# A change to a kernel

A Trainium2 kernel in Tile. Each change is traced through the code before it is run; then its result is given, and at the end why.

## The inputs

From the reference program:

~~~python
D_MODEL = 1024
BATCH = 1
SEQ = 512
DEPTH = 2
GRID_W = 64
CTX_LEN = 256
EPS = 1e-6
F32 = jnp.float32
MIX_WIDTH = D_MODEL
GROUP_W = MIX_WIDTH // 4
A_WIDTH = GROUP_W
A_HD = 64
A_HEADS = A_WIDTH // A_HD
MLP_CHUNK = 128
B_WIDTH = GROUP_W
B_HD = 64
B_HEADS = B_WIDTH // B_HD
GATE_RANK = 16
GATE_TEMP = 16.0
GLA_CHUNK = 64
C_WIDTH = GROUP_W
S5_IN = 16
S5_GROUPS = C_WIDTH // S5_IN
S5_STATE = 64
DT_MIN = 1e-3
DT_MAX = 1e-1
D_WIDTH = GROUP_W
MLA_HEADS = 4
MLA_NOPE = 64
MLA_ROPE = 32
MLA_V = D_WIDTH // MLA_HEADS
MLA_Q_RANK = 224
MLA_KV_RANK = 96
ROPE_BASE = 10000.0
Q_BLOCK = 128
D_FF = 2816
CONV_W = 3
A_COLS = 2 * A_WIDTH
B_COLS = 4 * B_WIDTH + 2 * GATE_RANK
C_COLS = C_WIDTH
D_COLS = MLA_Q_RANK + MLA_KV_RANK + MLA_ROPE
IN_COLS = A_COLS + B_COLS + C_COLS + D_COLS
SPLITS = (A_COLS, A_COLS + B_COLS, A_COLS + B_COLS + C_COLS)
kernel_name = "hybrid_headgroup_diffusion_block"
~~~

The reference program's inputs, by name, type and shape:

~~~text
x: float32 [1, 512, 1024]
c: float32 [1, 1024]
ctx: float32 [1, 256, 1024]
c_ctx: float32 [1024]
w_mod: float32 [2, 1024, 6144]
b_mod: float32 [2, 6144]
g_pre_mix: float32 [2, 1024]
g_post_mix: float32 [2, 1024]
g_pre_ffn: float32 [2, 1024]
g_post_ffn: float32 [2, 1024]
w_in: float32 [2, 1024, 2176]
sgu_norm: float32 [2, 4, 64]
sgu_w: float32 [2, 4, 128, 128]
sgu_b: float32 [2, 4, 128]
gla_w_gate: float32 [2, 2, 16, 256]
gla_b_gate: float32 [2, 2, 256]
gla_norm: float32 [2, 4, 64]
s5_a_re: float32 [2, 2, 16, 64]
s5_a_im: float32 [2, 2, 16, 64]
s5_log_dt: float32 [2, 2, 16]
s5_b_re: float32 [2, 2, 16, 64, 16]
s5_b_im: float32 [2, 2, 16, 64, 16]
s5_c_re: float32 [2, 2, 16, 16, 64]
s5_c_im: float32 [2, 2, 16, 16, 64]
s5_d: float32 [2, 16, 16]
s5_w_glu: float32 [2, 256, 256]
s5_b_glu: float32 [2, 256]
mla_q_norm: float32 [2, 224]
mla_w_uq: float32 [2, 224, 384]
mla_kv_norm: float32 [2, 96]
mla_w_ukv: float32 [2, 96, 512]
w_out: float32 [2, 1024, 1024]
ffn_w_up: float32 [2, 1024, 5632]
ffn_conv_w: float32 [2, 3, 5632]
ffn_conv_b: float32 [2, 5632]
ffn_w_down: float32 [2, 2816, 1024]
~~~

## The kernel

This version passes the check below. Parts that the changes do not touch are left out, as marked.

~~~python
from contextlib import nullcontext
from types import SimpleNamespace
import numpy as np
import concourse.bass as bass
import concourse.tile as tile
from concourse import mybir
F32 = mybir.dt.float32
F32R = mybir.dt.float32r
I32 = mybir.dt.int32
U8 = mybir.dt.uint8
AF = mybir.ActivationFunctionType
ALU = mybir.AluOpType
AX = mybir.AxisListType
PSUM = bass.MemoryType.PSUM
L = 2
D = 1024
NX, NCX = 512, 256
T = NX + NCX
KT = D // 128
FF = 2816
MFF = FF // 128
EPS = 1e-6
CHUNKS = [6, 6, 6, 4]
NCH = T // 8
KDVE = 5
PB = 3
AHD = 0
AHO = 0
KORDER = [0, 5, 1, 2, 6, 3, 4, 7]
WIN_U = ["cq", "q", "k", "vb", "r", "c", "ck", "ua", "va"]
def _offsets(sizes):
    off, o = {}, 0
    for n, s in sizes:
        off[n] = (o, s)
        o += s
    return off, o
COLS, NCOLS = _offsets([
# ... lines 38 to 41 left out
SM, NSM = _offsets([
# ... lines 43 to 46 left out
CST, NCST = _offsets([("ident", 128), ("m2", 64), ("rope", 512), ("pk", 128)])
# ... lines 48 to 65 left out
WU, NW = w_units()
TAG_BUFS = {"pg": 2, "pb2": 1, "pb1": 2, "px2": 1, "pc1": 2, "pd2": 1, "pe2": 1, "pe1": 2, "pd1": 2, "pf": 6, "pn": 2, "pn4": 1, "pm": 3}
class Net:
    def __init__(self, tc, a):
        self.tc, self.nc, self.a = tc, tc.nc, a
        self.uid = 0
        self.nsplit, self.lo_pool = 0, True
        self.psd = {}
        self.gate = None
    def pool(self, name, bufs=1, space=None, side=None):
        kw = {} if space is None else {"space": space}
        if side:
            kw["side"] = side
        return self.tc.tile_pool(name=name, bufs=bufs, reuse_waits="tile", **kw)
    def t(self, pool, shape, tag, dt=F32, bufs=None):
        self.uid += 1
        bufs = bufs or TAG_BUFS.get(tag)
        kw = {} if bufs is None else {"bufs": bufs}
        return pool.tile(list(shape), dt, tag=tag, name=f"{tag}_{self.uid}", **kw)
    def col(self, l, name, j=0):
        o = COLS[name][0] + j
        return self.cols[l][:, o:o + 1]
    def load_sm(self, l, name, tile_ap, rows=(0, 128)):
        o, n = SM[name]
        self.nc.sync.dma_start(tile_ap, self.a["sm"][l, rows[0]:rows[1], o:o + n])
    def rsqrt(self, pool, src, n, scale, tag):
        nc = self.nc
        y = self.t(pool, [128, n], tag + "y")
        nc.vector.tensor_scalar(y[:], src, scale, EPS, op0=ALU.mult, op1=ALU.add)
        nc.gpsimd.tensor_tensor(y[:], y[:], self.mhalf[:, 0:1].to_broadcast([128, n]), op=ALU.pow)
        return y
    def bcast(self, out, colv):
        self.nc.tensor.matmul(out, colv.to_broadcast([128, 128]), self.ident, start=True, stop=True)
# ... lines 99 to 102 left out
        self.ident, self.m2 = cst[:, 0:128], cst[:, 128:192]
# ... lines 104 to 116 left out
    def load_w(self, l, key):
        o, nk, c = WU[key]
        raw = self.t(self.wp, [128, 2048], "raw", bufs=2)
        with self.behind(self.gate):
            self.nc.sync.dma_start(raw[:, :nk * c], self.a["w"][l, :, o:o + nk * c])
        return raw[:, :nk * c].rearrange("p (k c) -> p k c", k=nk)
    def split(self, src, n, ahead=0):
        with self.tc.high_priority(ahead) if ahead else nullcontext():
            return self.split_(src, n)
    def split_(self, src, n):
        nc = self.nc
        hi = self.t(self.wp, [128, 1024], "whi", F32R, bufs=3)
# ... lines 129 to 139 left out
    def mm3(self, out, pairs):
        n = len(pairs)
        for i, ((lh, ll), (rh, rl)) in enumerate(pairs):
            self.nc.tensor.matmul(out, lh, rh, start=i == 0, stop=False)
            self.nc.tensor.matmul(out, lh, rl, start=False, stop=False)
            self.nc.tensor.matmul(out, ll, rh, start=False, stop=i == n - 1)
    def gemm_fm(self, wv, nk, rhs, px, pc, groups):
        for g in groups:
            out = px[:, g * 256:(g + 1) * 256] if g < 2 else pc
            self.mm3(out, [((wv[0][:, k, :], wv[1][:, k, :]), rhs(k, g)) for k in range(nk)])
    def hrhs(self, k, g):
        return self.hh[g][:, k, :], self.hl[g][:, k, :]
    def mod_tile(self, l, m, after=None, pool1=False):
        nc = self.nc
        raw = self.t(self.wp, [128, D], "rawm", bufs=2)
        nc.sync.dma_start(raw[:], self.a["wmod"][l, m])
        with self.behind(after):
            self.mod_dot(l, raw[:], m, 0)
            if not pool1:
                self.mod_dot(l, raw[:], m, 1)
        if pool1:
            self.mod_dot_pool(l, raw[:], m, 1)
    def mod_tile_pool(self, l, m):
        raw, prod = (self.t(self.wp, [128, D], "rawm", bufs=2) for _ in range(2))
        with self.behind(self.gate):
            self.nc.sync.dma_start(raw[:], self.a["wmod"][l, m])
        for w, out in ((0, prod), (1, raw)):
            with self.behind(self.last_table):
                self.nc.gpsimd.tensor_tensor(out[:], raw[:], self.silu[:, w, :], op=ALU.mult)
            self.nc.scalar.activation(out[:], out[:], AF.Copy, accum_out=self.modacc[l][:, w, m:m + 1])
    def behind(self, after):
        return self.tc.issue_after(after.ins) if after is not None else nullcontext()
    def mod_dot(self, l, wt, m, w):
        junk = self.t(self.wp, [128, D], "junk", mybir.dt.bfloat16, bufs=1)
        self.nc.vector.scalar_tensor_tensor(junk[:], wt, 1.0, self.silu[:, w, :], op0=ALU.mult, op1=ALU.mult,
                                            accum_out=self.modacc[l][:, w, m:m + 1])
    def mod_dot_pool(self, l, wt, m, w):
        self.nc.gpsimd.tensor_tensor(wt, wt, self.silu[:, w, :], op=ALU.mult)
        self.nc.scalar.activation(wt, wt, AF.Copy, accum_out=self.modacc[l][:, w, m:m + 1])
    def mod_part(self, l, p, k0=0, k1=8, which=(0, 1)):
        nc = self.nc
        for w in which:
            v = self.modacc[l][:, w, p * 8 + k0:p * 8 + k1]
            nc.vector.tensor_tensor(v, v, self.cols[l][:, p * 8 + k0:p * 8 + k1], op=ALU.add)
            if p in (1, 4):
                g = COLS["gpm" if p == 1 else "gpf"][0]
                nc.vector.scalar_tensor_tensor(v, v, 1.0, self.cols[l][:, g + k0:g + k1], op0=ALU.add, op1=ALU.mult)
            if p in (2, 5):
                g = COLS["gqm" if p == 2 else "gqf"][0]
                nc.vector.tensor_tensor(v, v, self.cols[l][:, g + k0:g + k1], op=ALU.mult)
    def modc(self, l, part, k, g):
        return self.modacc[l][:, 1 if g == 2 else 0, part * 8 + k:part * 8 + k + 1]
    def feature_rstd(self, pool, psp, ptag, width, pv):
        nc = self.nc
        ps = self.t(psp, [128, width], ptag)
# ... lines 195 to 206 left out
    def pool_copy(self, pool, pb):
        sb = self.t(pool, [128, 256], "npb", bufs=2)
        self.nc.scalar.copy(sb[:], pb)
        return sb[:]
    def pre_norm(self, l, part, g, pv, pool, psp, ptag):
        self.modulate(l, part, g, pv, pool, self.feature_rstd(pool, psp, ptag, 512, pv))
    def modulate(self, l, part, g, pv, pool, pb):
# ... lines 214 to 216 left out
        for k in KORDER:
# ... lines 218 to 227 left out
            else:
                nc.vector.scalar_tensor_tensor(u[:], xk, sc, pb, op0=ALU.mult, op1=ALU.mult)
                nc.scalar.activation(hh, u[:], AF.Identity, bias=sh)
                nc.vector.scalar_tensor_tensor(hl, u[:], sh, hh.bitcast(F32), op0=ALU.add, op1=ALU.subtract)
    def new_h(self, g):
        self.hh[g] = self.t(self.hp, [128, KT, 256], f"hh{g}", F32R)
        self.hl[g] = self.t(self.hp, [128, KT, 256], f"hl{g}", F32R)
# ... lines 235 to 270 left out
        def tl(tag, shape=(128, n)):
            return self.t(p, shape, tag)
# ... lines 273 to 292 left out
        def at(ri, d, j, m=1):
            if d == 0:
                return pw[:, ri, 0, j:j + m, :]
            return pw[:, ri, 1, 8 - j - m + 1:8 - j + 1, :]
# ... lines 297 to 370 left out
            def ld(nm, tag):
                dst = tl(tag, (128, 16, 16))
                o = SM[nm][0] + d * 256
                with self.behind(self.gate):
                    nc.sync.dma_start(dst[:].rearrange("p a b -> p (a b)"), self.a["sm"][l, :, o:o + 256])
                return dst
# ... lines 377 to 402 left out
                def co(c):
                    return c[:, :, gs].rearrange("p j g -> p g j").unsqueeze(3).to_broadcast(sh)
# ... lines 405 to 422 left out
                def ce(c):
                    return c[:, d:d + 8, gs].rearrange("p j g -> p g j").unsqueeze(3).to_broadcast(sh2)
# ... lines 425 to 443 left out
    def mixer_c(self, l, uf, store, p, psp, p1, ctx_out):
# ... lines 445 to 447 left out
        tn = T if ctx_out else NX
# ... lines 449 to 455 left out
        U = self.t(p, [128, 16, NCH], "s5u")
# ... lines 457 to 462 left out
        V = self.t(p, [128, 1 + NCH, 32], "s5v")[:].rearrange("p k (r d g) -> p k r d g", r=2, d=2)
        nc.vector.memset(V[:, 0], 0.0)
        for d in range(2):
            for gh in range(2):
                E = self.t(p, [128, 8, 128], "s5e", bufs=2)
# ... lines 468 to 487 left out
        Q = self.t(p, [128, 2, 16, NCH], "s5a")[:].rearrange("p a b c -> p (a b c)")
        rev = lambda v: v.rearrange("p b (r c) -> p b r c", r=2)
        def step(src, dst, m, n):
            q = Q[:, :2 * n * 32].rearrange("p (j b c) -> p j b c", j=2, b=n)
            tt(q, lam[:, m - 1].unsqueeze(2).to_broadcast([128, 2, n, 32]),
               src.unsqueeze(1).to_broadcast([128, 2, n, 32]), op=ALU.mult)
            tt(dst, dst, q[:, 0], op=ALU.add)
            tt(rev(dst), rev(dst), rev(q[:, 1])[:, :, ::-1], op=ALU.add)
# ... lines 496 to 514 left out
        H = self.t(p, [128, 2, 16, NCH], "s5a")
# ... lines 516 to 526 left out
        Y = self.t(p, [128, 1 + NCH, 32], "s5v")[:, :64].rearrange("p a b -> p (a b)").rearrange(
            "p (t g o) -> p t g o", t=8, g=16)
        for g0 in range(0, 16, 4):
            G = self.t(p, [128, 2, 4, 128], "s5e", bufs=2)
            nc.sync.dma_start(G[:], ev["G"][:, :, g0:g0 + 4])
            TB = self.t(p, [128, 4, 128], "s5t", bufs=2)
# ... lines 533 to 561 left out
        for m in range(2):
# ... lines 563 to 571 left out
            store(m, th)
    def mixer_b(self, l, e, gl, pg, psp, ctx_out):
        nc = self.nc
        tt, ts, stt = nc.vector.tensor_tensor, nc.vector.tensor_scalar, nc.vector.scalar_tensor_tensor
        ni = 6 if ctx_out else 4
        tn = ni * 128
# ... lines 578 to 587 left out
        for hp in range(2):
# ... lines 589 to 690 left out
        tt(onv, onv, rs[:].unsqueeze(2).to_broadcast([128, 4 * ni, 64]), op=ALU.mult)
        yield
        rt = e.r
        hg = self.t(p, [128, 2], "bhg")
        o = COLS["gnb"][0]
        ts(hg[:], self.cols[l][:, o:o + 2], 0.5, None, op0=ALU.mult)
        for hp in range(2):
            th = self.t(pg, [128, 6, 4, 64], "bsc")[:].rearrange("p i h t -> p (i h t)")[:, :tn]
            nc.scalar.activation(th, rt[:, hp, :tn], AF.Tanh, scale=0.5)
            stt(rt[:, hp, :tn], th, 1.0, rt[:, hp, :tn], op0=ALU.add, op1=ALU.mult)
            ps = self.t(self.psp, [128, 1024], p2)
            for i in range(ni):
                nc.tensor.transpose(ps[:, i * 128:(i + 1) * 128],
                                    on[:, i, 2 * hp:2 * hp + 2, :].rearrange("p h v -> p (h v)"), self.ident)
            stt(rt[:, hp, :tn], ps[:, :tn], hg[:, hp:hp + 1], rt[:, hp, :tn], op0=ALU.mult, op1=ALU.mult)
    def mixer_a(self, l, ut, vt, wk, p, p2, ctx_out):
        nc = self.nc
        tt, stt = nc.vector.tensor_tensor, nc.vector.scalar_tensor_tensor
        ni = 6 if ctx_out else 4
        tn = ni * 128
        self.load_sm(l, "wsp", wk[:, :512])
        self.load_sm(l, "bsp", wk[:, 512:768])
# ... lines 713 to 722 left out
        vv = vt[:, :ni].rearrange("p i (h d) -> p (i h) d", d=64)
        tt(vv, vv, rs[:].unsqueeze(2).to_broadcast([128, 4 * ni, 64]), op=ALU.mult)
        for hp in range(2):
            ps = self.t(self.psp, [128, 1024], p2)
            for hr in range(2):
                h = 2 * hp + hr
                for i in range(ni):
                    nc.tensor.matmul(ps[hr * 64:hr * 64 + 64, i * 128:(i + 1) * 128], vt[:, i, h * 64:h * 64 + 64],
                                     ws[:, h, :], start=True, stop=True)
            stt(tm[:, :tn].rearrange("p (i t) -> p i t", t=128), ps[:, :tn].rearrange("p (i t) -> p i t", t=128), self.col(l, "gna", hp),
                bs[:, hp, :].unsqueeze(1).to_broadcast([128, ni, 128]), op0=ALU.mult, op1=ALU.add)
            tt(ut[:, hp, :tn], tm[:, :tn], ut[:, hp, :tn], op=ALU.mult)
    def h_slot(self, tag, dt=F32):
        v = self.t(self.hp, [128, KT, 256], tag, F32R)
        v = v[:].rearrange("p k t -> p (k t)")
        self.h_rest = v[:, 2 * T:].bitcast(F32)
        v = v[:, :2 * T].rearrange("p (a t) -> p a t", a=2)
        return v if dt == F32R else v.bitcast(dt)
    def turn(self, w):
        pools = self.psd[w]
        pools.append(pools.pop(0))
        pool, tag = pools[-1]
        return self.t(pool, [128, 512 * w], tag)
    def latent_norms(self, l, cq, ck, p, p2, p1, ctx_out):
        nc = self.nc
        ts, stt = nc.vector.tensor_scalar, nc.vector.scalar_tensor_tensor
        tn = T if ctx_out else NX
        nq = tn // 128
        ps = self.t(self.psp, [128, 512], p1)
        for o, src, rows, n in ((6, ck, 96, T), (0, cq[:, 0], 128, tn), (12, cq[:, 1], 96, tn)):
            for t0 in range(0, n, NX):
                w = min(NX, n - t0)
                q = self.t(p, [128, NX], "wg")
                nc.scalar.activation(q[:rows, :w], src[:rows, t0:t0 + w], AF.Square)
                for j in range(w // 128):
                    c = o + t0 // 128 + j
                    nc.tensor.matmul(ps[:, c:c + 1], q[:rows, j * 128:(j + 1) * 128], self.ones[:rows, 0:1],
                                     start=True, stop=True)
        ms = self.t(p, [128, 12], "dms")
        nc.vector.memset(ms[:], 1.0)
        ts(ms[:, :nq], ps[:, :nq], 1.0 / 224, None, op0=ALU.mult)
        stt(ms[:, :nq], ps[:, 12:12 + nq], 1.0 / 224, ms[:, :nq], op0=ALU.mult, op1=ALU.add)
        ts(ms[:, 6:12], ps[:, 6:12], 1.0 / 96, None, op0=ALU.mult)
        rs = self.rsqrt(p, ms[:], 12, 1.0, "dr")
        for which, srcs in ((1, [(ck, 96, "kvn", 0)]),
                            (0, [(cq[:, 0], 128, "qn", 0), (cq[:, 1], 96, "qn", 1)])):
            n = T if which else tn
            pb = self.t(self.psp, [128, 1024], p2)
            for j in range(n // 128):
                self.bcast(pb[:, j * 128:(j + 1) * 128], rs[:, which * 6 + j:which * 6 + j + 1])
            for src, rows, cn, cj in srcs:
                stt(src[:rows, :n], src[:rows, :n], self.col(l, cn, cj)[:rows], pb[:rows, :n],
                    op0=ALU.mult, op1=ALU.mult)
    def mixer_d(self, l, cq, ck, store, p, pg, ctx_out):
        nc = self.nc
        tt, ts, stt = nc.vector.tensor_tensor, nc.vector.tensor_scalar, nc.vector.scalar_tensor_tensor
        tn = T if ctx_out else NX
        segs = ((0, 512), (512, 256))
        qsegs = segs if ctx_out else segs[:1]
        o = CST["rope"][0]
        cst = self.t(p, [128, NCST - NC0], "dcst")
        nc.sync.dma_start(cst[:], self.a["cst"][:, NC0:])
        rope, pk = cst[:, :512], cst[:, 512:]
        wk = self.t(pg, [128, NX], "wg")
        self.load_sm(l, "wukv", wk[:96], rows=(0, 96))
        wq = self.t(p, [128, 2, 512], "dwq")
        self.load_sm(l, "wuq", wq[:].rearrange("p a b -> p (a b)"))
        nq = tn // 128
        r0, r1 = slice(64, 96), slice(96, 128)
        ph = {"pr": self.h_slot("hl1"), "pt": self.h_slot("hl2")}
        tmp = self.h_rest
        def rotate(dst, ps):
            tt(dst[r0, :NX], ps[r0, :NX], rope[r0], op=ALU.mult)
            tt(tmp[r0], ps[r1, :NX], rope[r1], op=ALU.mult)
            tt(dst[r0, :NX], dst[r0, :NX], tmp[r0], op=ALU.add)
        kr = self.t(pg, [128, T], "brs")
        ps = self.turn(2)
        for t0, tw in segs:
            nc.tensor.matmul(ps[:, t0:t0 + tw], pk[96:128, :], ck[96:128, t0:t0 + tw], start=True, stop=True)
        rotate(kr, ps)
        nc.scalar.copy(kr[r0, NX:], ps[r0, NX:T])
        V = self.t(p, [128, 6, 256], "dv")
        for i in range(0, 6, 4):
            n = min(4, 6 - i)
            ps = self.turn(2)
            for j in range(n):
                nc.tensor.matmul(ps[:, j * 256:(j + 1) * 256], ck[:96, (i + j) * 128:(i + j + 1) * 128],
                                 wk[:96, 256:512], start=True, stop=True)
            nc.scalar.copy(V[:, i:i + n].rearrange("p i c -> p (i c)"), ps[:, :n * 256])
        scale = float(96 ** -0.5)
        qh2, ql2, kh2, kl2 = (self.h_slot(x, F32R) for x in ("hh0", "hh1", "hh2", "hl0"))
        def project(h):
            hr = h % 2
            ps = self.turn(2)
            for t0, tw in segs:
                nc.tensor.matmul(ps[:64, t0:t0 + tw], wk[:96, h * 64:h * 64 + 64], ck[:96, t0:t0 + tw],
                                 start=True, stop=True)
            nc.scalar.activation(kh2[:64, hr], ps[:64, :T], AF.Copy)
            tt(kl2[:64, hr], ps[:64, :T], kh2[:64, hr].bitcast(F32), op=ALU.subtract)
            if h < 2:
                nc.scalar.activation(kh2[r0, hr], kr[r0], AF.Copy)
                tt(kl2[r0, hr], kr[r0], kh2[r0, hr].bitcast(F32), op=ALU.subtract)
            f = self.t(p, [128, T], "df")
            ps = self.turn(2)
            hs = slice(h * 128, (h + 1) * 128)
            for t0, tw in qsegs:
                for j, r in ((0, 128), (1, 96)):
                    nc.tensor.matmul(ps[:, t0:t0 + tw], wq[:r, j, hs], cq[:r, j, t0:t0 + tw],
                                     start=j == 0, stop=j == 1)
            nc.scalar.copy(f[:64, :tn], ps[:64, :tn])
            rotate(f, ps)
            if ctx_out:
                nc.scalar.copy(f[r0, NX:], ps[r0, NX:T])
            nc.scalar.activation(qh2[:96, hr, :tn], f[:96, :tn], AF.Copy, scale=scale)
            stt(ql2[:96, hr, :tn], f[:96, :tn], scale, qh2[:96, hr, :tn].bitcast(F32), op0=ALU.mult, op1=ALU.subtract)
        it = 0
        ot = {}
        def attend(h, qt):
            hp, hr, i = h // 2, h % 2, it % 2
            qs = slice(qt * 128, (qt + 1) * 128)
            kg = (0, 1, 2) if qt < 4 else (2,)
            k0 = kg[0] * 256
            nk = len(kg) * 256
            ps = self.turn(2)
            for g in kg:
                gs = slice(g * 256, (g + 1) * 256)
                self.mm3(ps[:, g * 256 - k0:g * 256 - k0 + 256],
                         [((qh2[:96, hr, qs], ql2[:96, hr, qs]), (kh2[:96, hr, gs], kl2[:96, hr, gs]))])
            mx = self.t(p, [128, 3], "dmx", bufs=4)
            nc.vector.tensor_reduce(mx[:, 0:1], ps[:, :nk], axis=AX.X, op=ALU.max, negate=True)
            pr, pp = (self.t(self.pe, [128, T], x, bufs=PB)[:] if self.pe else ph[x][:, i] for x in ("pr", "pt"))
            nc.scalar.activation(pr[:, :nk], ps[:, :nk], AF.Exp, bias=mx[:, 0:1],
                                 accum_out=mx[:, 1:2])
            nc.vector.reciprocal(mx[:, 2:3], mx[:, 1:2])
            for a, b in ((0, 384), (384, 768)) if nk == 768 else ((0, 256),):
                pt = self.turn(1)
                for j in range(a, b, 128):
                    nc.tensor.transpose(pt[:, j - a:j - a + 128], pr[:, j:j + 128], self.ident)
                if a:
                    nc.vector.tensor_copy(pp[:, a:b], pt[:, :b - a])
                else:
                    nc.scalar.copy(pp[:, a:b], pt[:, :b - a])
            po = pt[:, 384:448]
            for j in range(nk // 128):
                nc.tensor.matmul(po, pp[:, j * 128:(j + 1) * 128], V[:, k0 // 128 + j, h * 64:h * 64 + 64],
                                 start=j == 0, stop=j == nk // 128 - 1)
            return ts(ot[hp][:, qt, hr * 64:hr * 64 + 64], po, mx[:, 2:3], None, op0=ALU.mult)
        for h in range(2):
            project(h)
        for h in range(4):
            hp = h // 2
            if h % 2 == 0:
                ot[hp] = self.t(p, [128, 6, 128], "dot")
            for qt in range(nq):
                last = attend(h, qt)
                it += 1
            if h == 0:
                yield
            if h < 2:
                project(h + 2)
            if h % 2:
                ps = self.turn(2)
                for qt in range(nq):
                    nc.tensor.transpose(ps[:, qt * 128:(qt + 1) * 128], ot[hp][:, qt], self.ident)
                mix = self.t(p, [128, T], "df")
                nc.scalar.copy(mix[:, :tn], ps[:, :tn])
                store(hp, mix)
    def conv(self, l, j, px, pc, pool, tag):
        nc = self.nc
        n = T if pc is not None else NX
        z = self.t(pool, [128, T], tag)
        w0, w1, w2, b = (self.col(l, x, j) for x in ("cw0", "cw1", "cw2", "cb"))
        for p, o, m in ((px, 0, NX), (pc, NX, NCX))[:2 if pc is not None else 1]:
            nc.scalar.activation(z[:, o:o + m], p[:, :m], AF.Identity, bias=b, scale=w1)
            for w, d, s in ((w0, 1, 0), (w2, 0, 1)):
                self.last = nc.vector.scalar_tensor_tensor(z[:, o + d:o + d + m - 1], p[:, s:s + m - 1], w,
                                               z[:, o + d:o + d + m - 1], op0=ALU.mult, op1=ALU.add)
        return z
    def ffn_up(self, l, m, groups, fp, psp):
        nc = self.nc
        ctx = 2 in groups
        n = T if ctx else NX
        raw = self.load_w(l, ("up", m))
        pc2 = self.t(psp, [128, 2, 256], "pf") if ctx else None
        zz = []
        for half in range(2):
            wv = self.split(raw[:, :, half * 128:half * 128 + 128], 1024)
            px = self.t(psp, [128, 512], "pf")
            pc = pc2[:, half, :] if ctx else None
            self.gemm_fm(wv, KT, self.hrhs, px, pc, groups)
            zz.append(self.conv(l, m + half * MFF, px, pc, fp, f"z{half}"))
# ... lines 914 to 916 left out
        gt = self.t(fp, [128, 2, T], "g", F32R, bufs=8)
        nc.scalar.activation(gt[:, 0, :n], zg[:, :n], AF.Copy)
        nc.vector.tensor_tensor(gt[:, 1, :n], zg[:, :n], gt[:, 0, :n].bitcast(F32), op=ALU.subtract)
        return gt
    def ffn_down(self, l, c, gts, passes, y, psp, done):
        nc = self.nc
        nk = CHUNKS[c]
        for groups in passes:
            for j in range(4):
                raw = self.load_w(l, ("down", c, j))
                for half in range(2):
# ... lines 928 to 934 left out
                    if 2 in groups:
                        segs.append((512, 256, (2,)))
                    for t0, tw, gg in segs:
                        ps = self.t(psp, [128, 512], "pf")
                        for g in gg:
                            o = g * 256 - t0
                            gs = slice(g * 256, g * 256 + 256)
                            self.mm3(ps[:, o:o + 256],
                                     [((wv[0][:, k, :], wv[1][:, k, :]), (gts[k][:, 0, gs], gts[k][:, 1, gs]))
                                      for k in range(nk)])
                        if c == 0:
                            nc.scalar.copy(y[:, m, t0:t0 + tw], ps[:, :tw])
                        else:
                            nc.vector.tensor_tensor(y[:, m, t0:t0 + tw], y[:, m, t0:t0 + tw], ps[:, :tw], op=ALU.add)
            for g in groups:
                done(g)
    def load_x(self, pool, src, n, bufs=8, js=range(4)):
        xs = []
        for j in js:
            x = self.t(pool, [128, 2, T], "g", bufs=bufs)
            self.nc.sync.dma_start(x[:, :, :n], src[:, 2 * j:2 * j + 2, :n])
            xs.append(x)
        return xs
    def xview(self, xs, g):
        return lambda i: xs[i][:, :, g * 256:g * 256 + 256]
    def run(self, out):
        from contextlib import ExitStack
# ... lines 962 to 965 left out
        self.hp = es.enter_context(self.pool("h"))
        dr = es.enter_context(tc.tile_pool(name="dram", bufs=1, space=bass.MemoryType.DRAM))
        self.hh, self.hl = {}, {}
        self.load_consts(cp)
        self.silu = self.t(cp, [128, 2, D], "silu")
# ... lines 971 to 973 left out
        xd = self.t(dr, [128, KT, T], "dx")
        md = self.t(dr, [128, KT, T], "dmixr")
        psls, tabs = self.pool("psb", space=PSUM), self.pool("tab0", side="right")
        self.psp = psls.__enter__()
        tables = self.s5_tables(0, tabs.__enter__(), self.psp, "pb1")
        next(tables)
        with self.pool("start") as sp, self.pool("ps0", space=PSUM, side="right") as psp:
            ct = self.t(sp, [128, KT, 2], "ct")
            nc.sync.dma_start(ct[:], a["ct"])
            cc = self.t(self.wp, [128, 2048], "raw", bufs=2)
            nc.sync.dma_start(cc[0:1, :], a["cc"].rearrange("w k -> (w k)").unsqueeze(0))
            on1 = self.t(sp, [1, 128], "on1")
            nc.vector.memset(on1[:], 1.0)
            nc.scalar.activation(ct[:], ct[:], AF.Silu)
            pm = [self.t(psp, [128, 512], "pm") for _ in range(3)]
            for k in range(KT):
                wm = self.t(sp, [128, 1536], "wm", bufs=4)
                ld = nc.sync.dma_start(wm[:], a["wmod0"][k])
                for j in range(3):
                    mm = nc.tensor.matmul(pm[j][0:2, :], ct[:, k, :], wm[:, j * 512:(j + 1) * 512],
                                          start=k == 0, stop=k == KT - 1)
            xg, wd = [], {}
            with self.behind(ld):
                for g in range(3):
                    x = self.t(sp, [128, KT, 256], "xg", bufs=3)
                    ld = nc.sync.dma_start(x[:], a["xt"][:, :, g * 256:g * 256 + 256])
                    xg.append(x)
                    for m in range(12, 16) if g == 0 else ():
                        wd[m] = self.t(sp, [128, D], "wd", bufs=4)[:]
                        nc.sync.dma_start(wd[m], a["wmod"][0, m])
                    if g == 0:
                        raw0 = self.load_w(0, ("in", "c"))
            self.gate = ld
            sl = self.silu[:].rearrange("p w k -> p (w k)")
            for j in range(4):
# ... lines 1009 to 1011 left out
                nc.scalar.activation(sl[:, j * 512:(j + 1) * 512], ps, AF.Silu)
            pt = self.t(psp, [128, 512], "pm")
            for j in range(3):
                row = self.t(sp, [2, 512], "row", bufs=1)
                nc.scalar.copy(row[:], pm[j][0:2, :])
                for i in range(4):
                    o = 8 * j + 2 * i
                    nc.tensor.transpose(pt[:, o:o + 2], row[:, i * 128:(i + 1) * 128], self.ident[:2, :2])
            nc.vector.tensor_copy(self.modacc[0][:, :, 0:12], pt[:, :24].rearrange("p (m w) -> p w m", w=2))
            for g in range(3):
                x = xg[g]
                pb = self.feature_rstd(sp, *((self.psp, "pb2", 1024) if g % 2 else (psp, "pn4", 512)),
                                       lambda i: x[:, 2 * i:2 * i + 2, :])
                for k in range(KT):
                    nc.vector.tensor_tensor(x[:, k, :], x[:, k, :], pb, op=ALU.mult)
# ... lines 1027 to 1031 left out
            for g in range(3):
                self.new_h(g)
                for k in range(KT):
                    xk = xg[g][:, k, :]
                    sh, sc = self.modc(0, 0, k, g), self.modc(0, 1, k, g)
                    hh, hl = self.hh[g][:, k, :], self.hl[g][:, k, :]
                    e = nc.gpsimd if k % 2 else nc.vector
                    e.tensor_scalar(xk, xk, sc, sh, op0=ALU.mult, op1=ALU.add)
                    nc.scalar.activation(hh, xk, AF.Copy)
                    nc.vector.tensor_tensor(hl, xk, hh.bitcast(F32), op=ALU.subtract)
        xsrc = a["xt"]
        for l in range(L):
            self.lo_pool = True
            ctx = l < L - 1
            G = (0, 1, 2) if ctx else (0, 1)
            tn = T if ctx else NX
            self.mixers(l, ctx, md, (psls, tabs, raw0, tables) if l == 0 else None)
            self.lo_pool = True
            with self.pool("f") as fp, self.pool("psf", space=PSUM) as psp:
                xs = self.load_x(fp, xsrc, tn)
                with self.pool("y1") as yp:
                    y = self.t(yp, [128, KT, T], "y")
                    for g in G:
                        gs = slice(g * 256, g * 256 + 256)
                        self.new_h(g)
                        for k in range(0, KT, 2):
                            ks = slice(k, k + 2)
                            mt = self.t(yp, [128, 2, 256], "mixt", bufs=2)
                            nc.sync.dma_start(mt[:], md[:, ks, gs])
                            nc.scalar.activation(self.hh[g][:, ks], mt[:], AF.Copy)
                            nc.vector.tensor_tensor(self.hl[g][:, ks], mt[:], self.hh[g][:, ks].bitcast(F32),
                                                    op=ALU.subtract)
                    for groups in ((0, 1), (2,)) if ctx else ((0,), (1,)):
                        for j in range(4):
                            raw = self.load_w(l, ("out", j))
                            for half in range(2):
                                m = 2 * j + half
                                wv = self.split(raw[:, :, half * 128:half * 128 + 128], 1024, AHO)
                                for g in groups:
                                    ps = self.t(psp, [128, 512], "pf")
                                    self.mm3(ps[:, :256], [((wv[0][:, k, :], wv[1][:, k, :]), self.hrhs(k, g))
                                                           for k in range(KT)])
                                    nc.scalar.copy(y[:, m, g * 256:g * 256 + 256], ps[:, :256])
                        for g in groups:
                            yv = lambda i, g=g: y[:, 2 * i:2 * i + 2, g * 256:g * 256 + 256]
                            self.post_norm(l, 2, g, yv, self.xview(xs, g), fp, psp, "pn")
                            self.pre_norm(l, 3, g, self.xview(xs, g), fp, psp, "pn")
                for j in range(4):
                    nc.sync.dma_start(xd[:, 2 * j:2 * j + 2, :tn], xs[j][:, :, :tn])
                if ctx:
                    with self.pool("tab1") as tp:
                        for _ in self.s5_tables(1, tp, psp, "pn"):
                            pass
                with self.pool("y2") as yp:
                    y = self.t(yp, [128, KT, T], "y")
                    m = 0
                    pend = None
                    todo = [(l, 40 + i) for i in range(8)] + [(l + 1, i) for i in range(48)] if ctx else []
                    for c in range(4):
                        gts = []
                        for i in range(CHUNKS[c]):
                            gts.append(self.ffn_up(l, m, G, fp, psp))
                            if ctx:
                                for _ in range(3):
                                    if todo:
                                        self.mod_tile(*todo.pop(0), after=self.last)
                            m += 1
                            if i == 0 and pend:
                                self.ffn_down(l, pend[0], pend[1], [G], y, psp, lambda g: None)
                        pend = (c, gts)
                    if ctx:
                        self.mod_part(l, 5)
                        for p in range(6):
                            self.mod_part(l + 1, p)
                    xs = self.load_x(fp, xd, tn)
                    def done(g):
                        yv = lambda i: y[:, 2 * i:2 * i + 2, g * 256:g * 256 + 256]
                        xv = self.xview(xs, g)
                        self.post_norm(l, 5, g, yv, xv, fp, psp, "pn")
                        gs = slice(g * 256, g * 256 + 256)
                        for j in range(4):
                            if ctx:
                                nc.sync.dma_start(xd[:, 2 * j:2 * j + 2, gs], xs[j][:, :, gs])
                            else:
                                nc.sync.dma_start(out[:, 2 * j:2 * j + 2, gs], xs[j][:, :, gs])
                        if ctx:
                            self.pre_norm(l + 1, 0, g, xv, fp, psp, "pn")
                    self.ffn_down(l, pend[0], pend[1], [(g,) for g in G], y, psp, done)
            xsrc = xd
        es.close()
    def mixers(self, l, ctx, md, early=None):
        nc = self.nc
        G = (0, 1, 2) if ctx else (0, 1)
        G3 = (0, 1, 2)
        tn = T if ctx else NX
        mps = self.pool("mp")
        mp = mps.__enter__()
        cq = self.t(mp, [128, 2, T], "cq")
        ck = self.t(mp, [128, T], "ck")
        def fm(wv, groups):
            px = pc = None
            if 0 in groups:
                px = self.t(self.psg, [128, 512], "pg")
                self.gemm_fm(wv, KT, self.hrhs, px, None, [g for g in groups if g < 2])
            if 2 in groups:
                pc = self.t(self.psg, [128, 512], "pg")
                self.gemm_fm(wv, KT, self.hrhs, None, pc[:, :256], [2])
            return px, pc
        def half(raw, i):
            return self.split(raw[:, :, i * 128:i * 128 + 128], 1024)
        def evac(dst, px, pc, rows=slice(0, 128), func=AF.Copy):
            nc.scalar.activation(dst[:, :NX], px[rows], func)
            if pc is not None:
                nc.scalar.activation(dst[:, NX:], pc[rows, :256], func)
        def tmajor(name, groups, sink):
            raw = self.load_w(l, ("in", name))
            wvs = [self.split(raw[:, 4 * q:4 * q + 4, :], 1024) for q in range(2)]
            for g in groups:
                ps = self.t(self.psg, [128, 512], "pg")
                for j in range(2):
                    js = slice(j * 128, j * 128 + 128)
                    self.mm3(ps[:, j * 256:j * 256 + 256],
                             [((self.hh[g][:, k, js], self.hl[g][:, k, js]),
                               (wvs[k // 4][0][:, k % 4, :], wvs[k // 4][1][:, k % 4, :])) for k in range(KT)])
                sink(g, ps)
        def store(o, k, mix):
            nc.sync.dma_start(md[:, o + k, :tn], mix[:, :tn])
        psls, tabs, raw, tables = early or (self.pool("psb", space=PSUM), None, None, None)
        if not early:
            self.psp = psls.__enter__()
        pcs = self.pool("pcp", space=PSUM, side="right")
        pcp = pcs.__enter__()
        psgs = self.pool("psg", space=PSUM)
        self.psg = psgs.__enter__()
        mxs = self.pool("mx")
        px_ = mxs.__enter__()
        env = SimpleNamespace()
        def heads(n, x, groups):
            w = 256 * len(groups)
            raw = self.load_w(l, ("in", n))
            for hp in range(2):
                px, pc = fm(half(raw, hp), groups)
                for hr in range(2):
                    rs = slice(hr * 64, hr * 64 + 64)
                    evac(x[rs, 2 * hp + hr], px, pc, rs)
                    nc.sync.dma_start(x[64 - hr * 64:128 - hr * 64, 2 * hp + hr, :w], x[rs, 2 * hp + hr, :w])
        with self.pool("mc") as pm:
            uf = self.t(pm, [128, 1 + NCH, 32], "s5v")[:, :48, :].rearrange("p a b -> p (a b)").rearrange(
# ... lines 1180 to 1184 left out
            if tables:
                next(tables, None)
            self.mixer_c(l, uf, lambda k, t: store(4, k, t), pm, pcp, "pc1", ctx)
            x12 = self.t(px_, [128, 4, T], "x12")
            x6 = self.t(px_, [128, 1536], "x6")
# ... lines 1190 to 1192 left out
            for i in range(2):
                px, pc = fm(half(raw, i), G)
                evac(ut[:, i], px, pc, func=AF.Gelu_apprx_tanh)
            tmajor("va", G, lambda g, ps: nc.scalar.activation(
                va[:, 2 * g:2 * g + 2].rearrange("p i c -> p (i c)"), ps[:], AF.Gelu_apprx_tanh))
            self.mixer_a(l, ut, va, x6, px_, "pb2", ctx)
            for k in range(2):
                store(0, k, ut[:, k])
            raw = self.load_w(l, ("in", "cq"))
            for i in range(2):
                px, pc = fm(half(raw, i), G3 if i else G)
                evac(cq[:, i], px, pc)
            raw = self.load_w(l, ("in", "ck"))
            px, pc = fm(half(raw, 0), G3)
            evac(ck, px, pc)
            if tabs:
                tabs.__exit__(None, None, None)
            mgs = self.pool("mg", side="right")
            pg = mgs.__enter__()
            self.latent_norms(l, cq, ck, pg, "pb2", "pb1", ctx)
            b = self.mixer_b(l, env, cq[:, 1], pg, ("pb2", "pb1"), ctx)
            next(b)
            env.q = self.t(px_, [128, 4, T], "x12")
            heads("q", env.q, G)
            next(b)
            env.v = vb = self.t(px_, [128, 6, 256], "x6")
            tmajor("vb", G3, lambda g, ps: nc.scalar.copy(
                vb[:, 2 * g:2 * g + 2].rearrange("p i c -> p (i c)"), ps[:]))
        pcs.__exit__(None, None, None)
        with self.pool("mb") as env.p:
            env.k = self.t(env.p, [128, 4, T], "bk")
            env.r = rt = self.t(env.p, [128, 2, T], "rt")
            heads("k", env.k, G3)
            next(b)
            raw = self.load_w(l, ("in", "r"))
            for hp in range(2):
                px, pc = fm(half(raw, hp), G)
                evac(rt[:, hp], px, pc)
            next(b, None)
            for k in range(2):
                store(2, k, rt[:, k])
            psgs.__exit__(None, None, None)
            self.pe = None
            psds = self.pool("psd", space=PSUM, side="right")
            mds = self.pool("md", side="right")
            pd, psd = mds.__enter__(), psds.__enter__()
            self.psd = {2: [(psd, "pd2")], 1: [(psd, "pd1")]}
            d = self.mixer_d(l, cq, ck, lambda k, t: store(6, k, t), pd, pg, ctx)
            next(d)
        psls.__exit__(None, None, None)
        with self.pool("pse", space=PSUM) as pse, self.pool("me") as self.pe:
            self.psd = {2: [(pse, "pe2"), (psd, "pd2")], 1: [(pse, "pe1"), (psd, "pd1")]}
            next(d, None)
            if l == 0:
                for m in range(16, 40):
                    self.mod_tile_pool(0, m)
                for q in range(2, 5):
                    self.mod_part(0, q)
        psds.__exit__(None, None, None)
        mds.__exit__(None, None, None)
        mgs.__exit__(None, None, None)
        mxs.__exit__(None, None, None)
        mps.__exit__(None, None, None)
def lay_out(i):
    f = {k: np.asarray(v, dtype=np.float32) for k, v in i.items()}
    def kt(w):
        return w.reshape(-1, 128, w.shape[1]).transpose(1, 0, 2)
    def colv(v, n):
        v = np.asarray(v).reshape(-1)
        if v.size < n * 128:
            v = np.concatenate([v, np.zeros(n * 128 - v.size, np.float32)])
        return v.reshape(n, 128).T
    out = {}
    xt = np.concatenate([f["x"][0], f["ctx"][0]], 0).T
    out["xt"] = np.ascontiguousarray(xt.reshape(KT, 128, T).transpose(1, 0, 2))
    out["cc"] = np.ascontiguousarray(np.stack([f["c"][0], f["c_ctx"]]))
    out["ct"] = np.ascontiguousarray(out["cc"].reshape(2, KT, 128).transpose(2, 1, 0))
    out["wmod0"] = np.ascontiguousarray(f["w_mod"][0][:, :1536].reshape(KT, 128, 1536))
    out["wmod"] = np.ascontiguousarray(f["w_mod"].transpose(0, 2, 1).reshape(L, 48, 128, D))
    w = np.zeros((L, 128, NW), np.float32)
    sm = np.zeros((L, 128, NSM), np.float32)
    cl = np.zeros((L, 128, NCOLS), np.float32)
    win_cols = {"ua": np.arange(0, 256), "va": np.arange(256, 512), "q": np.arange(512, 768),
                "k": np.arange(768, 1024), "vb": np.arange(1024, 1280), "r": np.arange(1280, 1536),
                "c": np.arange(1568, 1824),
                "cq": np.concatenate([np.arange(1824, 2048), np.arange(1536, 1568)]),
                "ck": np.arange(2048, 2176)}
    perm = np.concatenate([np.arange(64, 96), 64 + np.arange(32).reshape(2, 2, 8)[:, ::-1].reshape(-1)])
    for l in range(L):
        def put(key, arr):
            o, nk, c = WU[key]
            w[l, :, o:o + nk * c] = kt(arr).reshape(128, nk * c)
# ... lines 1285 to 1296 left out
        def pc(name, v):
            o, n = COLS[name]
            cl[l, :, o:o + n] = colv(v, n)
# ... lines 1300 to 1307 left out
        def ps(name, v, r0=0):
            o, n = SM[name]
            v = np.asarray(v).reshape(v.shape[0], -1)
            sm[l, r0:r0 + v.shape[0], o:o + v.shape[1]] = v
# ... lines 1312 to 1323 left out
        def dup(v):
            return np.concatenate([v, v], 0)
# ... lines 1326 to 1341 left out
def constants():
    c = np.zeros((128, NCST), np.float32)
    def put(name, v, r0=0):
        o, n = CST[name]
        v = np.asarray(v, np.float32)
        c[r0:r0 + v.shape[0], o:o + v.shape[1]] = v
    put("ident", np.eye(128))
    s, t = np.arange(128)[:, None] % 64, np.arange(64)[None, :]
    put("m2", np.where(s < t, 1.0, np.where(s == t, 2.0, 0.0)))
    nf = 8
    inv = np.float32(10000.0) ** (-np.arange(nf, dtype=np.float32) / np.float32(nf))
    pos = np.stack([np.arange(NX) // 64, np.arange(NX) % 64]).astype(np.float32)
    ang = (pos[:, None, :] * inv[None, :, None]).astype(np.float32)
    cos, sin = np.cos(ang.astype(np.float64)), np.sin(ang.astype(np.float64))
# ... lines 1356 to 1364 left out
def kernel(**inputs):
# ... lines 1366 to 1369 left out
    aps = {k: nc.dram_tensor(k, v.shape, mybir.dt.from_np(v.dtype), kind="ExternalInput").ap()
           for k, v in arrays.items()}
    out = nc.dram_tensor("out_0_dram", (128, KT, NX), F32, kind="ExternalOutput").ap()
# ... lines 1373 to 1378 left out
~~~

## The check

Each version is built for the chip and then run in the instruction-level simulator with its race detector on. The run must end, and the outputs must be finite and agree with the reference within bounds. A version can fail by a data race, a semaphore race, a deadlock, NaN or inf, wrong values, a read of memory that it has not written, or a refusal by the build. The simulator fills memory that was never written with NaN and refuses most reads of bytes that still belong to an earlier tile. Tile gives a tile its slot at its first write; tiles of one tag take their slots in the order in which the code first writes them, while other ready work may be reordered; a deadlock over slots is found when the kernel is built.

## Change 1, to the kernel above

~~~diff
--- before.py
+++ after.py
@@ -789,7 +789,7 @@
         self.load_sm(l, "wuq", wq[:].rearrange("p a b -> p (a b)"))
         nq = tn // 128
         r0, r1 = slice(64, 96), slice(96, 128)
-        ph = {"pr": self.h_slot("hl1"), "pt": self.h_slot("hl2")}
+        ph = {"pr": self.h_slot("hh1"), "pt": self.h_slot("hl1")}
         tmp = self.h_rest
         def rotate(dst, ps):
             tt(dst[r0, :NX], ps[r0, :NX], rope[r0], op=ALU.mult)
@@ -810,9 +810,11 @@
                                  wk[:96, 256:512], start=True, stop=True)
             nc.scalar.copy(V[:, i:i + n].rearrange("p i c -> p (i c)"), ps[:, :n * 256])
         scale = float(96 ** -0.5)
-        qh2, ql2, kh2, kl2 = (self.h_slot(x, F32R) for x in ("hh0", "hh1", "hh2", "hl0"))
+        qs2 = [self.h_slot(x, F32R) for x in ("hh0", "hl0")]
+        kh2, kl2 = (self.h_slot(x, F32R) for x in ("hh2", "hl2"))
         def project(h):
             hr = h % 2
+            qh2, ql2 = qs2
             ps = self.turn(2)
             for t0, tw in segs:
                 nc.tensor.matmul(ps[:64, t0:t0 + tw], wk[:96, h * 64:h * 64 + 64], ck[:96, t0:t0 + tw],
@@ -844,6 +846,7 @@
             k0 = kg[0] * 256
             nk = len(kg) * 256
             ps = self.turn(2)
+            qh2, ql2 = qs2
             for g in kg:
                 gs = slice(g * 256, (g + 1) * 256)
                 self.mm3(ps[:, g * 256 - k0:g * 256 - k0 + 256],
@@ -867,26 +870,41 @@
                 nc.tensor.matmul(po, pp[:, j * 128:(j + 1) * 128], V[:, k0 // 128 + j, h * 64:h * 64 + 64],
                                  start=j == 0, stop=j == nk // 128 - 1)
             return ts(ot[hp][:, qt, hr * 64:hr * 64 + 64], po, mx[:, 2:3], None, op0=ALU.mult)
+        def heads(h):
+            nonlocal it
+            for qt in range(nq):
+                attend(h, qt)
+                it += 1
+        def finish(hp):
+            ps = self.turn(2)
+            for qt in range(nq):
+                nc.tensor.transpose(ps[:, qt * 128:(qt + 1) * 128], ot[hp][:, qt], self.ident)
+            for g in range(2):
+                gs = slice(g * 256, g * 256 + 256)
+                self.parts(g, slice(6 + hp, 7 + hp), ps[:, gs].unsqueeze(1))
+            if ctx_out:
+                mix = self.t(p, [128, T], "df")
+                nc.scalar.copy(mix[:, NX:], ps[:, NX:T])
+                store(hp, mix)
         for h in range(2):
             project(h)
-        for h in range(4):
-            hp = h // 2
-            if h % 2 == 0:
-                ot[hp] = self.t(p, [128, 6, 128], "dot")
-            for qt in range(nq):
-                last = attend(h, qt)
-                it += 1
-            if h == 0:
-                yield
-            if h < 2:
-                project(h + 2)
-            if h % 2:
-                ps = self.turn(2)
-                for qt in range(nq):
-                    nc.tensor.transpose(ps[:, qt * 128:(qt + 1) * 128], ot[hp][:, qt], self.ident)
-                mix = self.t(p, [128, T], "df")
-                nc.scalar.copy(mix[:, :tn], ps[:, :tn])
-                store(hp, mix)
+        ot[0] = self.t(p, [128, 6, 128], "dot")
+        heads(0)
+        yield
+        qs2 = [self.t(self.pe, [128, 2, T], x, F32R) for x in ("pq", "pl")]
+        project(2)
+        heads(1)
+        for g in range(2):
+            self.new_h(g)
+        project(3)
+        finish(0)
+        ot[1] = self.t(self.pe, [128, 6, 128], "dot")
+        for h in (2, 3):
+            heads(h)
+        finish(1)
+    def parts(self, g, ks, src):
+        self.nc.scalar.activation(self.hh[g][:, ks], src, AF.Copy)
+        self.nc.vector.tensor_tensor(self.hl[g][:, ks], src, self.hh[g][:, ks].bitcast(F32), op=ALU.subtract)
     def conv(self, l, j, px, pc, pool, tag):
         nc = self.nc
         n = T if pc is not None else NX
@@ -1051,16 +1069,13 @@
                 xs = self.load_x(fp, xsrc, tn)
                 with self.pool("y1") as yp:
                     y = self.t(yp, [128, KT, T], "y")
-                    for g in G:
+                    for g in G[2:]:
                         gs = slice(g * 256, g * 256 + 256)
                         self.new_h(g)
                         for k in range(0, KT, 2):
-                            ks = slice(k, k + 2)
                             mt = self.t(yp, [128, 2, 256], "mixt", bufs=2)
-                            nc.sync.dma_start(mt[:], md[:, ks, gs])
-                            nc.scalar.activation(self.hh[g][:, ks], mt[:], AF.Copy)
-                            nc.vector.tensor_tensor(self.hl[g][:, ks], mt[:], self.hh[g][:, ks].bitcast(F32),
-                                                    op=ALU.subtract)
+                            nc.sync.dma_start(mt[:], md[:, k:k + 2, gs])
+                            self.parts(g, slice(k, k + 2), mt[:])
                     for groups in ((0, 1), (2,)) if ctx else ((0,), (1,)):
                         for j in range(4):
                             raw = self.load_w(l, ("out", j))
@@ -1239,10 +1254,16 @@
             self.psd = {2: [(psd, "pd2")], 1: [(psd, "pd1")]}
             d = self.mixer_d(l, cq, ck, lambda k, t: store(6, k, t), pd, pg, ctx)
             next(d)
+        mxs.__exit__(None, None, None)
         psls.__exit__(None, None, None)
         with self.pool("pse", space=PSUM) as pse, self.pool("me") as self.pe:
             self.psd = {2: [(pse, "pe2"), (psd, "pd2")], 1: [(pse, "pe1"), (psd, "pd1")]}
             next(d, None)
+            for k in range(0, 6, 2):
+                mt = self.t(self.pe, [128, 2, NX], "mix")
+                nc.sync.dma_start(mt[:], md[:, k:k + 2, :NX])
+                for g in range(2):
+                    self.parts(g, slice(k, k + 2), mt[:, :, g * 256:g * 256 + 256])
             if l == 0:
                 for m in range(16, 40):
                     self.mod_tile_pool(0, m)
@@ -1251,7 +1272,6 @@
         psds.__exit__(None, None, None)
         mds.__exit__(None, None, None)
         mgs.__exit__(None, None, None)
-        mxs.__exit__(None, None, None)
         mps.__exit__(None, None, None)
 def lay_out(i):
     f = {k: np.asarray(v, dtype=np.float32) for k, v in i.items()}
~~~

### Trace

1. The hunks, in diff order.
- `ph` moves from tags `hl1`, `hl2` to `hh1`, `hl1`, so `tmp = self.h_rest` is now the tail of the `hl1` tile.
- `qh2, ql2` become the list `qs2` over `hh0`, `hl0`; `kh2, kl2` move to `hh2`, `hl2`.
- `project` and `attend` unpack `qs2` at each call.
- The head loop becomes `heads`, `finish` and straight code, with a new `qs2` (tags `pq`, `pl`), new `hh`/`hl` tiles for g = 0, 1, and a second `dot` in `self.pe`. A method `parts` is added.
- `run` builds `hh`/`hl` only for `G[2:]`.
- `mixers` closes `mx` before `me` opens, loads `mix` tiles of [128, 2, 512] from `md`, and drops the later exit.

2. The slots of the h pool. A tile is [128, 8, 256], 2048 words a partition. `h_slot` uses 1536 words as [2, 768] and leaves 512 as `h_rest`. The dict is evaluated in order, so `h_rest` ends in `hl1`. `tmp[r0]` needs 512 columns and has them. Six tags serve six tiles: `hh1` pr, `hl1` pt and tmp, `hh0`/`hl0` queries, `hh2`/`hl2` keys. No tag is taken twice, so this assignment is consistent.

3. Does `new_h(1)` take `hl1` while `tmp` is still in use? `new_h` runs before `project(3)`, and `project(3)` calls `rotate`, which writes and reads the old `hl1` tail. A slot is given at first write, and the first write to the new `hl1` is `self.parts(1, ...)` in `finish(0)`, after `project(3)` in the code. The new tile therefore waits for the old tile's last accessor, and that accessor does not depend on the new tile. There is no cycle. The same order covers `hh1`, whose last use as `ph["pr"]` is in `heads(0)`, because after the yield `self.pe` is set and `pr`, `pt` come from `me`.

4. Which query tile does each head read? Layer 0, nq = 6, by hand.
- `project(0)`: hr = 0, `qs2` = (hh0, hl0). `nc.scalar.activation(qh2[:96, hr, :tn], ...)` writes hh0[:96, 0]; `ql2` likewise writes hl0[:96, 0].
- `project(1)`: hr = 1, writing hh0[:96, 1] and hl0[:96, 1].
- `heads(0)`: `attend(0, 0..5)` reads hh0[:96, 0], which is written.
- `yield`; the generator resumes with `self.pe` open.
- `qs2 = [self.t(self.pe, [128, 2, T], x, F32R) for x in ("pq", "pl")]` rebinds the enclosing variable. `project` and `attend` are closures over it, so both now see pq and pl.
- `project(2)`: hr = 0, writing pq[:96, 0] and pl[:96, 0].
- `heads(1)`: `attend(1, qt)` has hr = 1 and unpacks `qh2, ql2 = qs2`, so it reads pq[:96, 1, qs] and pl[:96, 1, qs].

5. Does anything write pq[:, 1] before `heads(1)`? The writers of `qh2`/`ql2` are the last two lines of `project`, at index `h % 2`. After the rebinding the calls are `project(2)` (index 0) and `project(3)` (index 1). `project(3)` stands after `heads(1)`. Head 1's queries are in hh0[:, 1] and hl0[:, 1], and nothing copies them. The matmul `mm3(... (qh2[:96, 1, 0:128], ql2[:96, 1, 0:128]) ...)` at qt = 0 thus reads 512 bytes a partition in each tile, at offset 3072 and on, which this tile has never written. Could reordering put `project(3)` first? Its write to pq[:, 1] follows the reads in the code, so dependency tracking orders it as a write after a read. The read is unwritten on every schedule.

6. What do those bytes hold? pq and pl lie in `me`, opened after `mx` and `mb` close, so they may carry data of `x12`, `bk` and the like, or fill. Slot allocation itself raises nothing, because `project(2)` has given pq its slot by a first write to the other half. The read is of memory that the tile has not written, or that still counts as an earlier tile's. Either way the read precedes any value derived from it.

7. The store in `finish(0)`, layer 0, `ctx_out` true. `mix = self.t(p, [128, T], "df")` is a fresh tile; `nc.scalar.copy(mix[:, NX:], ps[:, NX:T])` writes columns 512 to 767. Then `store(hp, mix)` runs `nc.sync.dma_start(md[:, o + k, :tn], mix[:, :tn])` with tn = 768. Columns 0 to 511 of this `mix` are read unwritten; the slot last held the `f` of `project(3)`. Later readers of md for k = 6, 7 take only columns 512 and on, because `G[2:]` is (2,), but the DMA's source read still happens. This is a second read of the same kind, later in the program.

8. Operands of `parts`. `ps[:, gs].unsqueeze(1)` is [128, 1, 256], matching `hh[g][:, 6:7]`. ScalarE and VectorE may read PSUM, and the subtract has one PSUM input and one SBUF input, which the Trainium skill allows (PSUM page: at most one tensor input from PSUM). The outputs are SBUF. `ps` covers two banks; gs = 0:256 and 256:512 both lie in the first. Legal.

9. The loads `mt` of md planes 0 to 5. `store(0, k)`, `store(4, k)` and `store(2, k)` precede them, so planes 0 to 5 are written, and Tile tracks the dependency on `md`. With finish's planes 6 and 7, all eight of hh[0], hh[1] are filled before the out projection. The three `mix` tiles share one slot in turn and wait for the preceding `parts`. No cycle appears.

10. Pool order and space. `mx` is on top of the left SBUF stack once `mb` closes, and the later exits are right-side pools and then `mp`. `x12` and `x6` have no reader after `mixer_b`. `me` now holds 18432 (pr, pt) + 12288 (pq, pl) + 3072 (dot) + 4096 (mix) = 37888 bytes. The printed tiles of `mx` and `mb` held 18432 + 18432 = 36864 in the same region earlier, while `md` and `mg` were open, and the tiles of `mixer_b` in `env.p` are partly left out. The total cannot be formed, and the printed lines show no overflow.

11. Weighing. Pool order, slot turnover, operand rules and md coverage close. Step 5 is certain on every schedule and is met first: head 1 attends with query bytes in pq and pl that nobody wrote. Step 7 follows as a second unwritten read in layer 0. A NaN or a wrong score would be only a consequence of the step 5 read, so the forecast is that the run is stopped at a read of unwritten or foreign bytes.

Verdict before the run: it reads memory that it has not written, or goes out of bounds (chance of passing: 3 in 100).

### Result

The version read memory that it had not written, or went out of bounds.

~~~text
RuntimeError: Attempt to read data for sbuf tensor pq_493_3656 (id: 337) accessed memory that's potentially conflicting with
  - x12_357_2270 (line 84, 
~~~

## Trying a fix

Step 5 found it: `pq_493_3656` (id 337) is the new query tile's unwritten half, and `x12_357_2270` is the earlier owner that step 6 expected; line 84 belongs to the `x12` entry, which is cut. Queries must be chosen by head pair. Step 7's store needs mending too.

~~~diff
--- before.py
+++ after.py
@@ -811,9 +811,9 @@
             nc.scalar.copy(V[:, i:i + n].rearrange("p i c -> p (i c)"), ps[:, :n * 256])
         scale = float(96 ** -0.5)
-        qs2 = [self.h_slot(x, F32R) for x in ("hh0", "hl0")]
+        qs2 = [[self.h_slot(x, F32R) for x in ("hh0", "hl0")]]
         kh2, kl2 = (self.h_slot(x, F32R) for x in ("hh2", "hl2"))
         def project(h):
             hr = h % 2
-            qh2, ql2 = qs2
+            qh2, ql2 = qs2[h // 2]
             ps = self.turn(2)
             for t0, tw in segs:
@@ -847,5 +847,5 @@
             nk = len(kg) * 256
             ps = self.turn(2)
-            qh2, ql2 = qs2
+            qh2, ql2 = qs2[h // 2]
             for g in kg:
                 gs = slice(g * 256, (g + 1) * 256)
@@ -892,5 +892,5 @@
         heads(0)
         yield
-        qs2 = [self.t(self.pe, [128, 2, T], x, F32R) for x in ("pq", "pl")]
+        qs2.append([self.t(self.pe, [128, 2, T], x, F32R) for x in ("pq", "pl")])
         project(2)
         heads(1)
@@ -1253,5 +1253,5 @@
             pd, psd = mds.__enter__(), psds.__enter__()
             self.psd = {2: [(psd, "pd2")], 1: [(psd, "pd1")]}
-            d = self.mixer_d(l, cq, ck, lambda k, t: store(6, k, t), pd, pg, ctx)
+            d = self.mixer_d(l, cq, ck, lambda k, t: nc.sync.dma_start(md[:, 6 + k, NX:], t[:, NX:]), pd, pg, ctx)
             next(d)
         mxs.__exit__(None, None, None)
~~~

Heads 0 and 1 now read `hh0`/`hl0`, heads 2 and 3 read `pq`/`pl`, each half after its `project`. The new `hh0`/`hl0` are first written in `finish(0)`, after head 1's reads. The store moves only columns 512 to 767, all that later reads of planes 6 and 7 take. Tile sizes are unchanged, so space is not at risk. A race or fault hidden behind the first read remains possible, through left-out lines, but less likely. Chance of passing: 80 in 100.

The patched version passed the check.

The run confirms that both repairs together suffice in the simulator; the patched version was not run on a chip. The patch cures the fault: head 1 reads its own queries, and `project(2)` still stands before `heads(1)`, so no part of the change is given up. The store hunk was not tested alone. An equal place for it was `finish`, where copying `ps[:, :tn]` would have filled `mix`.

## Why change 1 failed

The deciding rule is in the check's text: the simulator refuses most reads of bytes that still belong to an earlier tile. Before the change one query pair served all four heads, so `project(1)` and head 1 shared a tile. By the code a chip would be harmed too: head 1 would be scored with leftover bytes and its output would be wrong (not run).

For the store the rule is the same: a DMA's source columns must have been written, even where nobody reads the result. Before the change `nc.scalar.copy(mix[:, :tn], ps[:, :tn])` filled all that was stored.

The trace in hindsight. The forecast was right, and step 5 decided it. The recount agrees: half a tile is 768 × 4 = 3072 bytes, one query block 128 × 4 = 512. Step 10's sums, 37888 and 36864 bytes, hold; it left the total open because parts of `mixer_b` are left out.

Step 7's second fault was not reached by the failing run, and no run shows it by itself. The patched version lacks it, since the store now takes `t[:, NX:]`. Nobody reads columns 0 to 511 of `md` for planes 6 and 7, so it would not alter a chip's result (not run).

To carry over. When a change rebinds a variable that inner functions share, list each later call with the index it reads, and check that the same index was written in the new tile before that read, and not only in the old one or later.
